# A change to a kernel

A Trainium2 kernel in Tile. Each change is traced through the code before it is run; then its result is given, and at the end why.

## The inputs

From the reference program:

~~~python
D_MODEL = 1024
BATCH = 1
SEQ = 128
DEPTH = 2
DEC_BATCH = 1
DEC_SEQ = 1024
PAST_LEN = 128
GRID_W = 64
HEAD_DIM = 64
CONV_CH = D_MODEL // 4
CONV_K = 31
ATTN_W = (D_MODEL - CONV_CH) // 2
GQA_HEADS = ATTN_W // HEAD_DIM
GQA_KV_HEADS = GQA_HEADS // 3
GQA_GROUP = GQA_HEADS // GQA_KV_HEADS
NA_HEADS = ATTN_W // HEAD_DIM
D_FF = 4 * D_MODEL
NA_WIN_R = 8
NA_WIN_C = 16
NA_CB = 16
NA_KC = NA_CB + NA_WIN_C
Q_BLOCK = 128
ROPE_THETA = 10000.0
EPS = 1e-6
NEG_INF = -1e30
kernel_name = 'hybrid_conv_gqa_natten_prefix_dit'
_drawn_inputs = setup_inputs
def setup_inputs(seed: int = 0) -> dict:
    key = jax.random.key(seed)
    ks = jax.random.split(key, 32)
    f32 = jnp.float32
    nrm = lambda k, shape, s: jax.random.normal(k, shape, f32) * s
    D = D_MODEL
    in_w = 2 * CONV_CH + (GQA_HEADS + 2 * GQA_KV_HEADS) * HEAD_DIM + 3 * NA_HEADS * HEAD_DIM
    return {
        'x_prompt': nrm(ks[0], (BATCH, SEQ, D), 1.0),
        'x_sample': nrm(ks[1], (DEC_BATCH, DEC_SEQ, D), 1.0),
        'cache_attn_k': nrm(ks[2], (DEC_BATCH, DEPTH, PAST_LEN, GQA_KV_HEADS, HEAD_DIM), 1.0),
        'cache_attn_v': nrm(ks[3], (DEC_BATCH, DEPTH, PAST_LEN, GQA_KV_HEADS, HEAD_DIM), 1.0),
        'cache_na_k': nrm(ks[4], (DEC_BATCH, DEPTH, PAST_LEN, NA_HEADS, HEAD_DIM), 1.0),
        'cache_na_v': nrm(ks[5], (DEC_BATCH, DEPTH, PAST_LEN, NA_HEADS, HEAD_DIM), 1.0),
        'c': nrm(ks[6], (DEC_BATCH, D), 1.0),
        'c_ctx': nrm(ks[7], (D,), 1.0),
        'ada_w': nrm(ks[8], (DEPTH, D, 6 * D), 0.5 * D ** -0.5),
        'ada_b': nrm(ks[9], (DEPTH, 6 * D), 0.02),
        'norm1_g': 1.0 + nrm(ks[10], (DEPTH, D), 0.05),
        'norm2_g': 1.0 + nrm(ks[11], (DEPTH, D), 0.05),
        'w_in': nrm(ks[12], (DEPTH, D, in_w), D ** -0.5),
        'conv_dw_w': nrm(ks[13], (DEPTH, CONV_K, CONV_CH), CONV_K ** -0.5),
        'conv_dw_b': nrm(ks[14], (DEPTH, CONV_CH), 0.02),
        'conv_ln_g': 1.0 + nrm(ks[15], (DEPTH, CONV_CH), 0.05),
        'conv_ln_b': nrm(ks[16], (DEPTH, CONV_CH), 0.02),
        'attn_q_g': 1.0 + nrm(ks[17], (DEPTH, HEAD_DIM), 0.05),
        'attn_k_g': 1.0 + nrm(ks[18], (DEPTH, HEAD_DIM), 0.05),
        'na_q_g': 1.0 + nrm(ks[19], (DEPTH, HEAD_DIM), 0.05),
        'na_k_g': 1.0 + nrm(ks[20], (DEPTH, HEAD_DIM), 0.05),
        'na_rpb': nrm(ks[21], (DEPTH, NA_HEADS, 2 * NA_WIN_R - 1, 2 * NA_WIN_C - 1), 0.5),
        'w_out': nrm(ks[22], (DEPTH, D, D), D ** -0.5),
        'mlp_w1': nrm(ks[23], (DEPTH, D, D_FF), D ** -0.5),
        'mlp_w2': nrm(ks[24], (DEPTH, D_FF, D), D_FF ** -0.5),
    }
def setup_inputs(seed=0):
    import zlib
    import numpy as np
    out = dict(_drawn_inputs(seed))
    spreads = {}
    factors = {'cache_attn_k': 8.0,
     'cache_attn_v': 8.0,
     'cache_na_k': 4.127,
     'cache_na_v': 3.272,
     'conv_dw_b': 8.0,
     'conv_ln_g': 7.632,
     'conv_ln_b': 8.0,
     'attn_q_g': 8.0,
     'na_q_g': 8.0,
     'na_rpb': 45.872}
    for name, (base, spread) in spreads.items():
        noise = np.random.default_rng([zlib.crc32(name.encode()), seed]).standard_normal(out[name].shape)
        drawn = base * np.exp(spread * noise) if base else spread * noise
        out[name] = __import__('jax').numpy.asarray(drawn.astype(out[name].dtype))
    for name, factor in factors.items():
        out[name] = (out[name] * factor).astype(out[name].dtype)
    return out
~~~

## The kernel

This version passes the check below. Parts that the changes do not touch are left out, as marked.

~~~python
from contextlib import ExitStack
from functools import partial
from itertools import chain
import numpy as np
import concourse.bass as bass
import concourse.tile as tile
from concourse import mybir
from concourse._compat import with_exitstack
from concourse.masks import make_identity
F32 = mybir.dt.float32
F32R = mybir.dt.float32r
ACTF = mybir.ActivationFunctionType
ALU = mybir.AluOpType
AX = mybir.AxisListType
D = 1024
NS = 1024
NP = 128
NT = NS + NP
KT = D // 128
DEPTH = 2
CONV_K = 31
DH = 64
EPS = 1e-6
NEG = -1e30
# ... lines 25 to 31 stand in the diff
CW = NS + 15 + NP
STEPS = {"A5": 1, "VN": 3}
NORM_WAYS = "vmpvmpvm"
def f32(ap):
    return ap.bitcast(F32)
@with_exitstack
def hybrid_step(ctx, tc, I, O, depth=DEPTH):
    nc = tc.nc
    pers = ctx.enter_context(tc.tile_pool(name="pers", bufs=1))
    dram = ctx.enter_context(tc.tile_pool(name="dram", bufs=1, space=bass.MemoryType.DRAM))
# ... lines 42 to 46 left out
        return f"{p}{count[0]}"
    def S(shape, dt=F32, n="s"):
        return pers.tile([128] + list(shape), dt, tag="S", bufs=N_S, name=nm(n))
    def T(shape, dt=F32, n="t"):
        return pers.tile([128] + list(shape), dt, tag="T", bufs=N_T, name=nm(n))
    def U(shape, dt=F32, n="u"):
        return pers.tile([128] + list(shape), dt, tag="U", bufs=N_U, name=nm(n))
    def V(shape, n="v"):
        return pers.tile([128] + list(shape), F32, tag="V", bufs=24, name=nm(n))
    def h_views():
        out, o = {}, 0
        for si in range(3):
            n = SEGS[si][1]
            out[si] = tuple(HA[:, o + x * KT * n:o + (x + 1) * KT * n].rearrange("p (k c) -> p k c", k=KT) for x in range(2))
            o += 2 * KT * n
        return out
    def c_block(x, kt):
        return HA.rearrange("p (r x k c) -> p x k r c", r=2, x=2, k=KT)[:, x, kt]
    def c_put(si, kt, o, n):
        if si < 2:
            return tuple(c_block(x, kt)[:, si, o:o + n] for x in range(2)) + ((lambda a: a),)
        return tuple(c_block(x, kt)[:, :, 512:HT] for x in range(2)) + ((lambda a: a.rearrange("p (r c) -> p r c", r=2)),)
    def P(n="ps"):
        return psum.tile([128, 512], F32, tag="p", bufs=8, name=nm(n))
    mm = nc.tensor.matmul
    def act(out, in_, func, scale=1.0, bias=0.0, **k):
        nc.scalar.activation(out=out, in_=in_, func=func, scale=scale, bias=bias, **k)
    def acopy(out, in_):
        nc.scalar.copy(out, in_)
    def tt(out, a, b, op, eng=None):
        (eng or nc.vector).tensor_tensor(out=out, in0=a, in1=b, op=op)
    def stt(out, a, s, b, op0, op1):
        nc.vector.scalar_tensor_tensor(out=out, in0=a, scalar=s, in1=b, op0=op0, op1=op1)
    def ts(out, a, s1, op0, s2=None, op1=None):
        k = {} if op1 is None else {"op1": op1}
        nc.vector.tensor_scalar(out=out, in0=a, scalar1=s1, scalar2=s2, op0=op0, **k)
# ... lines 83 to 86 left out
    HA, HF = (nc.alloc_sbuf_tensor_at(n, [128, 16 * NT], dt, offset=ARENA)[:, :] for n, dt in (("HA", F32R), ("HF", F32)))
    silc = pers.tile([128, KT, 2], F32, name="silc")
    vecs, gains, mod, A1, A2 = {}, {}, {}, {}, {}
    for l in range(depth):
        vecs[l] = pers.tile([128, 132], F32, name=f"vecs{l}")
        mod[l] = pers.tile([128, 2, 48], F32, name=f"mod{l}")
        A1[l] = pers.tile([128, 2, KT], F32, name=f"A1_{l}")
# ... lines 94 to 99 stand in the diff
        return vecs[l][:, 0:48]
    def n1g(l):
        return vecs[l][:, 48:56]
    def n2g(l):
        return vecs[l][:, 56:64]
    def dww(l, j, k):
# ... lines 106 to 108 left out
    def load(out, in_, eng=None):
        (eng or nc.sync).dma_start(out=out, in_=in_)
    stores = []
    def store(out, in_):
        stores.append([3, out, in_])
    def flush(every=False):
        for x in stores:
            x[0] -= 1
        while stores and (every or stores[0][0] <= 0):
            _, out, in_ = stores.pop(0)
            load(out, in_)
    def split(raw, hi, lo, eng=None):
        acopy(hi, raw)
        tt(lo, raw, f32(hi), ALU.subtract, eng)
    def rsq_start(q, y, m):
        act(y, q, ACTF.Ln, scale=1.0 / m, bias=eps)
        act(y, y, ACTF.Exp, scale=-0.5)
    def rsq_end(q, y, t, m):
        stt(t, y, -0.5 / m, y, ALU.mult, ALU.mult)
        stt(t, q, EPS * m, t, ALU.add, ALU.mult)
        stt(y, t, 1.5, y, ALU.add, ALU.mult)
    def sigmoid_of(dst, src):
        ts(dst, src, -1.0, ALU.mult, 44.0, ALU.min)
        sigmoid_end(dst)
    def sigmoid_end(dst):
        act(dst, dst, ACTF.Exp)
        act(dst, dst, ACTF.Ln, bias=ones[:, 0:1])
        act(dst, dst, ACTF.Exp, scale=-1.0)
    def modulation(l, groups, first=False):
        todo = [(r, k) for r in groups for k in range(KT)]
        ready = []
        def fetch():
            if todo:
                r, k = todo.pop(0)
                cols = slice(r * 2048, (r + 1) * 2048)
                if first:
                    if k % 2 == 0:
                        o = {0: 0, 2: 12288, 4: 4096, 6: 8192}[k]
                        aw = HF[:, o:o + 4096].rearrange("p (a b) -> p a b", a=2)
# ... lines 148 to 156 left out
        for _ in range(6 if first else 1):
# ... lines 158 to 195 left out
    def modulation_beside(l, rs):
        todo = [(r, k, b) for r in rs for k in range(KT) for b in range(2)]
        ready = []
        def fetch():
            if todo:
                r, k, b = todo.pop(0)
                aw = T([512], n="aw")
                c = r * 1024 + b * 512
                load(aw, I["ada_w"][l, k * 128:(k + 1) * 128, c:c + 512])
                ready.append(aw)
# ... lines 206 to 208 left out
        for r in rs:
            acc = [T([2, 256], n="macc") for _ in range(4)]
            for k in range(KT):
                for b in range(2):
                    aw = ready.pop(0)
                    for j in range(2):
                        x = aw[:, j * 256:(j + 1) * 256]
                        for s in range(2):
                            a = acc[2 * b + j][:, s, :]
                            if k == 0:
                                ts(a, x, silc[:, k, s:s + 1], ALU.mult)
                            else:
                                stt(a, x, silc[:, k, s:s + 1], a, ALU.mult, ALU.add)
# ... lines 222 to 225 left out
            for _ in range(3):
                yield
            for j in range(4):
                mm(ps[32 * j:32 * j + 1, :], ones[:, 0:1], acc[j].rearrange("p s c -> p (s c)"), start=True, stop=True)
            mt = T([512], n="mt")
# ... lines 231 to 236 left out
            for s in range(2):
                tt(mod[l][:, s, r * 8:(r + 1) * 8].rearrange("p (j b) -> p j b", j=4), ptv[:, s, :, :, 0],
                   ada_b(l)[:, r * 8:(r + 1) * 8].rearrange("p (j b) -> p j b", j=4), ALU.add)
                if r in (1, 4):
                    a, g = ((A1, n1g), (A2, n2g))[r == 4]
                    stt(a[l][:, s, :], mod[l][:, s, r * 8:(r + 1) * 8], 1.0, g(l), ALU.add, ALU.mult)
            yield
    def xs(k, si):
        return X[k][:, si, 0:512] if si < 2 else X[k][:, :, 512:HT] if si == 2 else X[k][:, si - 3, 512:HT]
# ... lines 246 to 254 stand in the diff
            if len(self.acc) < 2:
                a = room([self.n], n="nacc")
                act(like(self.si, a), x, ACTF.Square)
                self.acc.append(a)
# ... lines 259 to 265 stand in the diff
            ps = P("psn")
            mm(ps[:, 0:self.n], ones, self.acc[0], start=True, stop=True)
            room = T if self.n > 128 else U
            y = room([self.n], n="rstd")
            rsq_start(ps[:, 0:self.n], y, D)
            yield
            rsq_end(ps[:, 0:self.n], y, room([self.n], n="nt"), D)
            self.rstd_all = y
            self.acc = None
    def norm_out(parts, hi, lo):
        late = None
        for k in range(KT):
            way, jobs, c = NORM_WAYS[k], [], 0
            for si, rb, A, B in parts:
                n = SEGS[si][1]
                t = (T if n > 128 else U)([n], n="nx")
                jobs.append((t, hi[:, k, c:c + n], lo[:, k, c:c + n], xs(k, si), rb, A[:, k:k + 1], B[:, k:k + 1], partial(like, si)))
                c += n
            for t, _, _, x, rb, a, _, see in jobs:
                if way == "p":
                    tt(see(t), x, see(rb), ALU.mult, nc.gpsimd)
                else:
                    stt(see(t), x, a, see(rb), ALU.mult, ALU.mult)
            if late is not None:
                late()
            for t, h, _, _, _, a, b, _ in jobs:
                act(h if way == "v" else t, t, ACTF.Identity, scale=a if way == "p" else 1.0, bias=b)
                if way != "v":
                    acopy(h, t)
            def late(way=way, jobs=jobs):
                for t, h, l, _, _, _, b, _ in jobs:
                    if way == "v":
                        stt(l, t, b, f32(h), ALU.add, ALU.subtract)
                    else:
                        tt(l, t, f32(h), ALU.subtract, nc.gpsimd)
            if k == KT - 1:
                late()
            if k % 2:
                yield
    def run(g):
        for _ in g:
            pass
    def together(*gs):
        for _ in zip(*gs):
            yield
        for g in gs:
            run(g)
    def x_in(si, xt, nrm):
# ... lines 314 to 322 left out
    def prologue(pr):
# ... lines 324 to 344 left out
        norms = [Norm(si) for si in range(3)]
# ... lines 346 to 356 left out
        for _ in range(4):
            next(m0)
        gs = [nrm.rstd() for nrm in norms]
        for _ in range(2):
# ... lines 361 to 363 left out
        for _ in range(2):
            next(m0)
        pr.prep(nc.gpsimd)
        for _ in range(2):
# ... lines 368 to 390 left out
    def head_stats(x, nt):
        n = nt * (x.shape[2] // 64)
        sq = T([nt, x.shape[2]], n="sq")
# ... lines 394 to 408 left out
        L = Layer()
        L.l, L.unit, L.step, L.prepared, L.tabs = l, -1, -1, False, None
        L.dd = {c: dram.tile([128, 9, n * 128], F32, name=f"dd{c}_{l}")
                for c, n in (("A0", 4), ("A1", 4), ("A2", 2), ("A3", 4), ("A4", 4), ("A5", 2))}
        L.dv = {c: dram.tile([128, 9, n * 64], F32, name=f"dv{c}_{l}") for c, n in (("A2", 2), ("A5", 2), ("VN", 4))}
# ... lines 414 to 441 left out
    def post_rope(L, c, t, nt, xn, o):
        parts = [(0, 4, 0)] if c == "A0" else [(0, 2, 0), (128, 2, 1)]
# ... lines 444 to 459 left out
    def post(L, c, t, nt, ps):
        x = ps[:, 0:nt * 256].rearrange("p (t c) -> p t c", t=nt)
        o = T([nt, 256], n="o")
        lo, hi = slice(0, 128), slice(128, 256)
# ... lines 464 to 498 left out
    def tok_group(L, t, nt, w):
        ps = P("pst")
        for u in range(nt):
            o = ps[:, u * 256:(u + 1) * 256]
            for k in range(KT):
                hi, lo = stat(L, t + u, k)
# ... lines 505 to 510 left out
        ps = P("psf")
# ... lines 512 to 519 left out
    def conv_tap(L, j, k):
        cin, acc = L.cin[j], L.acc[j]
# ... lines 522 to 546 left out
    class Projection:
        def __init__(self, L):
            self.L = L
            self.seq = [(c, i) for c in ORDER for i in range(2)]
            self.raws = []
            self.w = {c: [] for c in ORDER}
        def fetch(self):
            if self.seq:
                c, i = self.seq.pop(0)
                raw = S([4, 256], n="wr")
# ... lines 557 to 562 left out
        def prep(self, eng=None):
            if self.raws:
                c, raw = self.raws.pop(0)
                hi, lo = S([4, 256], F32R, n="wh"), S([4, 256], F32R, n="wl")
# ... lines 567 to 571 left out
        def weights(self, c):
# ... lines 573 to 579 left out
        while si not in L.ready:
            next(pre, None)
    def conv_in(L, pr, pre, fill):
        L.cin, L.acc, w = [None, None], [None, None], [None, None]
# ... lines 584 to 592 left out
        for si in range(2):
# ... lines 594 to 621 left out
        L.tabs = next(L.tabs)
# ... lines 623 to 635 left out
    def project(L, pr, pre, fill):
# ... lines 637 to 639 left out
        for c in ORDER[2:]:
            for g, (t, nt) in enumerate(GROUPS):
# ... lines 642 to 644 left out
                two = post(L, c, t, nt, ps)
# ... lines 646 to 662 left out
        L.h = None
        flush(True)
    def conv_all(L):
        yield from conv_taps(L)
        l = L.l
        L.cin = None
        for si, o, n in OFFS:
# ... lines 670 to 675 left out
            for j in range(2):
                a = L.acc[j][:, o:o + n]
                stt(a, ps[:, 0:n], -1.0 / 256.0, a, ALU.mult, ALU.add)
                sq = T([n], n="lsq")
# ... lines 680 to 708 left out
        for si, o, n in OFFS:
# ... lines 710 to 716 left out
        L.acc = None
# ... lines 718 to 720 left out
        ps = P("pstr")
# ... lines 722 to 728 left out
    def kv_load(L, kind, p, ck, cv):
# ... lines 730 to 741 left out
        src = L.dv["A2"] if kind == "ka" else L.dv["A5"] if p == 0 else L.dv["VN"][:, :, (p - 1) * 128:p * 128]
# ... lines 743 to 779 left out
        ps = trans4([t[:, i] for i in range(n)])
# ... lines 781 to 795 left out
    class Direct:
        def __init__(self, L, kt, si, o, kb):
            self.L, self.kt, self.si, self.o, self.kb = L, kt, si, o, kb
# ... lines 799 to 813 left out
        def scores_na(self, qs, t, bias):
# ... lines 815 to 828 left out
            for j in range(2):
# ... lines 830 to 840 left out
                parts = [(p[:, 0:na], pa[:, 0:na], bf[:, d0 * 64:d0 * 64 + na]),
# ... lines 842 to 865 left out
        def transposes(self):
# ... lines 867 to 874 left out
            for g, jobs in enumerate(groups):
# ... lines 876 to 880 left out
                for x, (j, i) in enumerate(jobs):
                    o, n, _ = self.blocks[i]
# ... lines 883 to 911 left out
    def gqa(L):
# ... lines 913 to 981 left out
        def end(u, acc, R):
# ... lines 983 to 996 left out
            chi, clo, _ = c_put(si, 2 + p, 0, 512)
# ... lines 998 to 1007 left out
        ending, late = iter(()), None
        for u, (p, si) in enumerate(units):
# ... lines 1010 to 1012 left out
            acc = P("psacc")
            R = S([2, 512], n="R")
# ... lines 1015 to 1026 left out
            for kt in range(9):
# ... lines 1028 to 1039 left out
                late = partial(pv, kt, acc, pt, kbs, R, pts)
# ... lines 1041 to 1048 left out
        L.pend = ending
# ... lines 1050 to 1105 left out
        L.prepared = True
        yield
        steps = []
        for u, (p, si) in enumerate(units):
# ... lines 1110 to 1139 left out
    def attention(L, proj, fill, op, out):
# ... lines 1141 to 1151 left out
        for i, _ in enumerate(g):
            if i % 2:
                next(tail, None)
            next(fill, None)
            if L.unit == 5 and (not L.prepared or i in (6 * 18 - 5, 6 * 18 - 2)):
                next(n)
        run(tail)
        k = 0
        for _ in n:
            next(L.pend, None)
            next(fill, None)
            if L.step == 24:
                op.begin()
            if L.step > 25:
                for _ in range(2):
                    next(out)
        run(L.pend)
    class OutProj:
        def __init__(self, L):
            self.L = L
            self.raws, self.w = {}, {}
            self.next = 0
        def fetch(self):
            n, l = self.next, self.L.l
            if n < KT:
                X[n] = S([2, HT], n="X")
                load(X[n].rearrange("p t c -> p (t c)"), dx[l][:, n, :])
                r = S([KT, 128], n="wor")
                load(r, I["w_out"][l, :, n * 128:(n + 1) * 128].rearrange("(k p) n -> p k n", p=128))
                self.raws[n] = r
                self.next += 1
        def prep(self, n):
            if n in self.raws:
                self.w[n] = S([KT, 128], F32R, n="woh"), S([KT, 128], F32R, n="wol")
                split(self.raws.pop(n), *self.w[n])
# ... lines 1187 to 1190 left out
    def update(ps, x, g, n):
        stt(x[:, 0:HH], ps[0][:, 0:HH], g[:, 0, n:n + 1], x[:, 0:HH], ALU.mult, ALU.add)
        stt(x[:, HH:512], ps[1][:, 0:512 - HH], g[:, 0, n:n + 1], x[:, HH:512], ALU.mult, ALU.add)
        stt(x[:, 512:HT], ps[1][:, 512 - HH:HH], g[:, 1, n:n + 1], x[:, 512:HT], ALU.mult, ALU.add)
    def three(ps, wh, wl, bh, bl, start, stop):
        for z, (x, y) in enumerate(((wh, bh), (wh, bl), (wl, bh))):
            for h in range(2):
                mm(ps[h][:, 0:HH], x, y[:, h * HH:(h + 1) * HH], start=(start and z == 0), stop=(stop and z == 2), skip_group_check=True)
# ... lines 1199 to 1205 stand in the diff
                n, t = late.pop(0)
                load(dy[l][:, n, t * HT:(t + 1) * HT], X[n][:, t, :])
        def part(n, t):
            ps = [P("pso"), P("pso")]
            for k in range(KT):
                three(ps, w[n][0][:, k, :], w[n][1][:, k, :], c_block(0, k)[:, t, :], c_block(1, k)[:, t, :], k == 0, k == KT - 1)
                yield "begun"
            update(ps, X[n][:, t, :], g1, n)
            norms[t].add(n)
            norms[3 + t].add(n)
            keep()
            late.append((n, t))
            if t:
                w.pop(n)
        for n in range(KT):
            op.prep(n)
            if n == 0:
                yield from part(n, 0)
            op.prep(n + 1)
            if n:
                run(part(n, 0))
            op.fetch()
            if n < 4:
                run(part(n, 1))
        keep()
        g0 = norm2(L, 0, norms)
# ... lines 1232 to 1238 stand in the diff
        run(begin)
        run(g0)
        yield "rest"
        yield from norm2(L, 1, norms)
    OPS = ["B11", "B21", "B22", "T1", "T2", "T3", "T4"]
    ENDS = ("P2", "P4", "P3")
    PRODUCTS = {"P1": ("A11", "B11"), "P2": ("A12", "B21"), "P3": ("S4", "B22"), "P4": ("A22", "T4"),
                "P5": ("S1", "T1"), "P6": ("S2", "T2"), "P7": ("S3", "T3")}
    def ha(o, i, at=HA):
        return at[:, o + i * HT:o + (i + 1) * HT]
    def block(L, b, i):
        x = {"T1": (i, 0), "T3": (i, 1), "T4": (4 + i, 0), "B22": (4 + i, 1)}.get(b)
        lo = L.low[x[0]][:, x[1], :] if x else ha({"B11": 2304, "B21": 6912, "T2": 11520}[b], i)
        if b in ("T3", "T4"):
            return L.hi34[b][i // 2][:, i % 2, :], lo
        return ha({"B11": 0, "B21": 4608, "T2": 9216, "B22": 13824, "T1": 16128}[b], i), lo
    def norm2(L, t, norms):
        l = L.l
        gs = [norms[si].rstd() for si in (t, 3 + t)]
        for _ in range(3):
            for g in gs:
                next(g, None)
            yield
        def modulated(k):
            for s, si in enumerate((t, 3 + t)):
                x = xs(k, si)
                stt(x, x, A2[l][:, s, k:k + 1], norms[si].rstd_all, ALU.mult, ALU.mult)
# ... lines 1266 to 1302 stand in the diff
            self.raw, self.op = {}, {}
        def load1(self, g, names):
            for a in names:
                m, k = int(a[1]) - 1, int(a[2]) - 1
                r = T([4, 128], n="w1r")
                f = 2 * g + m
                load(r, I["mlp_w1"][self.l, k * 512:(k + 1) * 512, f * 128:(f + 1) * 128].rearrange("(k p) n -> p k n", p=128))
                self.raw[g, a] = r
        def sums1(self, g):
# ... lines 1312 to 1321 stand in the diff
            hi = T([4, 128], F32R, n="w1h")
            acopy(hi, r)
            lo = T([4, 128], F32R, n="w1l")
            tt(lo, r, f32(hi), ALU.subtract)
            self.op[g, a] = hi, lo
        def begin(self):
            self.load1(0, ("A11", "A12"))
            yield
            self.load1(1, ("A11", "A12"))
            self.split1(0, "A11")
            self.split1(0, "A12")
            yield
            self.split1(1, "A11")
            self.split1(1, "A12")
    def mlp(L, M, pre, fill, last):
        l = L.l
        g2 = mod[l][:, :, 40:48]
# ... lines 1339 to 1350 stand in the diff
            hi, lo = M.op.pop((g, a))
            for i in range(4):
                bh, bl = block(L, b, i)
                three(ps, hi[:, i, :], lo[:, i, :], bh, bl, begins and i == 0, i == 3 and p in ENDS)
            taken(g, p, ps)
# ... lines 1356 to 1414 stand in the diff
            g, p = seq[x]
            a = PRODUCTS[p][0]
            if (g, a) in M.op:
# ... lines 1418 to 1447 stand in the diff
                    continue
                steps += [(q, p, gi, (0, 1, 2, 3)) for gi in range(8)]
        early = len(steps)
# ... lines 1451 to 1470 stand in the diff
                    load(e, hd[l][OPS.index(PRODUCTS[p][1]), 8 * q + gi:8 * q + gi + 2].rearrange("g p c -> p g c"))
                    inputs[x], inputs[x + 1] = e[:, 0, :], e[:, 1, :]
        def ready2(x):
            if x >= len(steps) or x in weights:
                return
            q, p, gi, ns = steps[x]
            e = inputs.pop(x)
# ... lines 1478 to 1536 stand in the diff
            fetch(x + 4)
            if x < 8:
                X[x] = S([2, HT], n="X")
                load(X[x].rearrange("p t c -> p (t c)"), dy[l][:, x, :])
# ... lines 1541 to 1547 stand in the diff
            for j, n in enumerate(ns):
# ... lines 1549 to 1565 stand in the diff
        o, n = SEGS[si]
        def tokens(x, i):
            if si < 2:
                return x[:, i * 128:(i + 1) * 128]
            u = U([128], n="yu")
            nc.gpsimd.tensor_copy(like(2, u), x)
            return u
        for hh in halves:
            for i in range(n // 128):
                ps = P("psy")
                for k in range(4):
                    nc.tensor.transpose(ps[:, k * 128:(k + 1) * 128], tokens(xs(hh * 4 + k, si), i), ident)
                y = T([512], n="yo")
                (nc.scalar.copy if i % 2 else nc.vector.tensor_copy)(y, ps)
                dst = O["y_prompt"] if si == 2 else O["y_sample"][o + i * 128:o + (i + 1) * 128]
                load(dst[:, hh * 512:(hh + 1) * 512], y)
                yield
    def norm1(L, si, nrm, known=False):
        l = L.l
        if not known:
            yield from nrm.rstd()
        rb = nrm.rstd_all
        L.h = h_views()
        s = 0 if si < 2 else 1
        yield from norm_out([(si, rb, A1[l][:, s], mod[l][:, s, 0:8])], *L.h[si])
        L.ready.add(si)
    def spill(l, t):
        for k in range(KT):
            load(dx[l][:, k, t * HT:(t + 1) * HT], X[k][:, t, :])
    def send(g, x):
        try:
            g.send(x)
        except StopIteration:
            pass
    def begin_layer(l):
        L = make_layer(l)
        L.h, L.ready = {}, set()
        return L
    with tc.manual_schedule():
        L = begin_layer(0)
        pr = Projection(L)
        pre = prologue(pr)
        next(pre)
        fill = modulation(0, [1, 2])
        for l in range(depth):
            last = l == depth - 1
            op, M = OutProj(L), Mlp(l)
            out = out_proj(L, op, M)
            attention(L, project(L, pr, pre, fill), fill, op, out)
            run(fill)
            while next(out) == "begun":
                pass
# ... lines 1618 to 1627 stand in the diff
                nrm = Norm(0)
                for k in range(KT):
                    nrm.add(k)
                    if k % 2:
                        yield
                rstd = nrm.rstd()
# ... lines 1634 to 1642 left out
                run(rstd)
                yield
                for _ in norm1(N, 0, nrm, True):
                    yield
                    yield
                spill(N.l, 0)
                for _ in range(2):
# ... lines 1650 to 1658 stand in the diff
                for r in rstds:
                    next(r)
                yield
                spill(N.l, 1)
                for r in rstds:
                    next(r)
                yield
                for r in rstds:
                    run(r)
                yield from together(norm1(N, 2, norms[1], True), norm1(N, 1, norms[0], True))
            send(m, start())
            pre = rest_next()
            fill = modulation(l + 1, [1, 2])
            L = N
def _layout(x):
# ... lines 1674 to 1678 left out
    cc = np.stack([x["c"].reshape(KT, 128).T, x["c_ctx"].reshape(KT, 128).T], axis=2)
# ... lines 1680 to 1689 left out
    for a, p in enumerate((t // 64, t % 64)):
# ... lines 1691 to 1748 left out
~~~

## The check

Each version is built for the chip and then run in the instruction-level simulator with its race detector on. The run must end, and the outputs must be finite and agree with the reference within bounds. A version can fail by a data race, a semaphore race, a deadlock, NaN or inf, wrong values, a read of memory that it has not written, or a refusal by the build. The simulator fills memory that was never written with NaN and refuses most reads of bytes that still belong to an earlier tile. Tile gives a tile its slot at its first write; tiles of one tag take their slots in the order in which the code first writes them, while other ready work may be reordered; a deadlock over slots is found when the kernel is built.

## Change 1, to the kernel above

~~~diff
--- before.py
+++ after.py
@@ -25,7 +25,7 @@
 SEGS = [(0, 512), (512, 512), (1024, 128), (1024, 64), (1088, 64)]
 HT, HH = 576, 288
 ARENA = 229344 - 64 * NT
-EARLY = 3
+EARLY = 8
 POOL_TAPS = 22
 GPOOL = 6
 SCAN = 12
@@ -94,6 +94,7 @@
         A2[l] = pers.tile([128, 2, KT], F32, name=f"A2_{l}")
     dx = [dram.tile([128, KT, NT], F32, name=f"dx{l}") for l in range(depth)]
     dy = [dram.tile([128, KT, NT], F32, name=f"dy{l}") for l in range(depth)]
+    sd = [dram.tile([EARLY, 128, 2 * HT], F32, name=f"sd{l}") for l in range(depth)]
     hd = [dram.tile([7, 16, 128, HT], F32, name=f"hd{l}") for l in range(depth)]
     X = {}
     def ada_b(l):
@@ -246,9 +247,9 @@
     def like(si, a):
         return a.rearrange("p (r c) -> p r c", r=2) if si == 2 else a
     class Norm:
-        def __init__(self, si):
+        def __init__(self, si, engines=(nc.gpsimd, nc.vector)):
             self.si, self.n = si, SEGS[si][1]
-            self.acc = []
+            self.acc, self.engines = [], engines
         def add(self, k):
             x = xs(k, self.si)
             room = T if self.n > 128 else U
@@ -259,7 +260,7 @@
             else:
                 sq = room([self.n], n="nsq")
                 act(like(self.si, sq), x, ACTF.Square)
-                tt(self.acc[k % 2], self.acc[k % 2], sq, ALU.add, nc.vector if k % 2 else nc.gpsimd)
+                tt(self.acc[k % 2], self.acc[k % 2], sq, ALU.add, self.engines[k % 2])
         def rstd(self):
             tt(self.acc[0], self.acc[0], self.acc[1], ALU.add)
             yield
@@ -1199,7 +1200,7 @@
     def out_proj(L, op, M):
         l = L.l
         g1 = mod[l][:, :, 16:24]
-        norms = {si: Norm(si) for si in (0, 3, 1, 4)}
+        norms = {si: Norm(si, (nc.vector, nc.vector)) for si in (0, 3, 1, 4)}
         w, late = op.w, []
         def keep():
             while late:
@@ -1232,7 +1233,7 @@
         begin = M.begin()
         for n in range(4, KT):
             for k, _ in enumerate(part(n, 1)):
-                if k in (3, 7):
+                if k in (1, 4, 6):
                     next(g0, None)
             next(begin, None)
         keep()
@@ -1266,37 +1267,44 @@
             for s, si in enumerate((t, 3 + t)):
                 x = xs(k, si)
                 act(x, x, ACTF.Identity, bias=mod[l][:, s, 24 + k:25 + k])
-        def parts(b, i, src, eng=None):
+        late = []
+        def parts(b, i, src):
             hi, lo = block(L, b, i)
             acopy(hi, src)
-            tt(lo, src, f32(hi), ALU.subtract, eng)
+            if late:
+                late.pop()()
+            late.append(partial(tt, lo, src, f32(hi), ALU.subtract))
         if t == 0:
             for i in range(4):
                 for b, k in (("B11", i), ("B21", 4 + i)):
                     modulated(k)
-                    parts(b, i, X[k][:, 0, :], nc.gpsimd if k > 3 else None)
-                yield
+                    parts(b, i, X[k][:, 0, :])
+                    yield
+            late.pop()()
             return
         L.hi34 = {b: [S([2, HT], F32R, n="hi34") for _ in range(2)] for b in ("T3", "T4")}
+        modulated(0)
+        modulated(4)
         for i in range(4):
-            modulated(i)
-            modulated(4 + i)
+            if i < 3:
+                modulated(i + 1)
+                modulated(5 + i)
+                yield
             x1, x2, y1, y2 = X[i][:, 0, :], X[i][:, 1, :], X[4 + i][:, 0, :], X[4 + i][:, 1, :]
-            hi, lo = block(L, "T2", i)
             raw = ha(11520, i, HF)
             tt(x1, x2, x1, ALU.subtract)
             tt(raw, y2, x1, ALU.subtract)
-            acopy(hi, raw)
-            tt(x2, y2, x2, ALU.subtract, nc.gpsimd)
-            tt(y1, y1, raw, ALU.subtract, nc.gpsimd)
-            tt(lo, raw, f32(hi), ALU.subtract)
+            parts("T2", i, raw)
+            tt(x2, y2, x2, ALU.subtract)
+            tt(y1, y1, raw, ALU.subtract)
             yield
         L.low = {}
         for k in range(KT):
             L.low[k] = S([2, HT], F32R, n="low")
             for u, b in enumerate(("T1", "T3") if k < 4 else ("T4", "B22")):
-                parts(b, k % 4, X[k][:, u, :], nc.gpsimd if u else None)
-            yield
+                parts(b, k % 4, X[k][:, u, :])
+            yield
+        late.pop()()
     class Mlp:
         def __init__(self, l):
             self.l = l
@@ -1312,10 +1320,10 @@
             r = {a: self.raw[g, a] for a in ("A11", "A12", "A21", "A22")}
             for s in ("S1", "S2", "S4"):
                 self.raw[g, s] = r[s] = T([4, 128], n="w1" + s)
-            tt(r["S1"], r["A21"], r["A22"], ALU.add, nc.gpsimd)
-            tt(r["S2"], r["S1"], r["A11"], ALU.subtract, nc.gpsimd)
+            tt(r["S1"], r["A21"], r["A22"], ALU.add)
+            tt(r["S2"], r["S1"], r["A11"], ALU.subtract)
             tt(r["A21"], r["A11"], r["A21"], ALU.subtract)
-            tt(r["S4"], r["A12"], r["S2"], ALU.subtract, nc.gpsimd)
+            tt(r["S4"], r["A12"], r["S2"], ALU.subtract)
             self.raw[g, "S3"] = self.raw.pop((g, "A21"))
         def split1(self, g, a):
             r = self.raw.pop((g, a))
@@ -1339,12 +1347,22 @@
         banks, ev, stores = {}, {}, []
         def keep(n=0):
             while len(stores) > n:
-                b, g, x = stores.pop(0)
-                load(hd[l][OPS.index(b), g], x)
+                load(*stores.pop(0))
+        region = {"A12": 0, "A11": 4096, "A21": 8192, "A22": 12288}
+        def w2(b, gi):
+            return HF[:, region[b] + gi * 512:region[b] + (gi + 1) * 512]
+        def load2(b, q, gi):
+            m, k = int(b[1]) - 1, int(b[2]) - 1
+            f = 2 * (8 * q + gi) + k
+            load(w2(b, gi), I["mlp_w2"][l, f * 128:(f + 1) * 128, m * 512:(m + 1) * 512])
+        def chain_of(g, p):
+            if p in ("P5", "P3"):
+                return "c"
+            return ("a" if p in ("P1", "P2") else "b") if g < EARLY else "d" if p == "P2" else "a"
         def product(g, p):
             a, b = PRODUCTS[p]
-            chain = {"P1": "a", "P2": "a", "P5": "c", "P3": "c"}.get(p, "b")
-            begins = p in ("P1", "P6", "P5")
+            chain = chain_of(g, p)
+            begins = (g, chain) not in banks
             if begins:
                 banks[g, chain] = [P("ps" + chain), P("ps" + chain)]
             ps = banks[g, chain]
@@ -1356,59 +1374,82 @@
             if p in ENDS:
                 del banks[g, chain]
         def squared(x):
-            stt(x, x, 0.0, x, ALU.max, ALU.mult)
+            act(x, x, ACTF.Relu)
+            act(x, x, ACTF.Square)
         def taken(g, p, ps):
+            early = g < EARLY
             if p == "P1":
                 ev[g] = [S([2, HT], n="ev")]
             if p == "P6":
                 ev[g].append(S([2, HT], n="ev"))
-            s1, h11 = ev[g][0][:, 0, :], ev[g][0][:, 1, :]
-            u2 = u3 = None
-            if len(ev[g]) > 1:
-                u2, u3 = ev[g][1][:, 0, :], ev[g][1][:, 1, :]
+            e1 = ev[g][0]
+            e2 = ev[g][1] if len(ev[g]) > 1 else e1
+            s1, h11 = e1[:, 0, :], e1[:, 1 if early else 0, :]
+            u2, u3 = (e2[:, 0, :], e2[:, 1, :]) if early else (e1[:, 1, :], e2[:, 0, :])
+            h21 = s1 if early else e2[:, 1, :]
             for h in range(2):
                 c = slice(h * HH, (h + 1) * HH)
                 x = ps[h][:, 0:HH]
-                if p == "P1":
-                    acopy(s1[:, c], x)
-                elif p == "P2":
-                    act(h11[:, c], x, ACTF.Relu)
-                    tt(h11[:, c], x, h11[:, c], ALU.mult)
+                to = {"P1": s1, "P2": h11, "P6": u2, "P5": u3, "P7": u3, "P3": u2, "P4": h21}[p][:, c]
+                if p in ("P1", "P5") or p == "P6" and not early:
+                    acopy(to, x)
+                elif p == ("P2" if early else "P4"):
+                    act(to, x, ACTF.Relu)
+                    tt(to, x, to, ALU.mult)
                 else:
-                    o, i = {"P6": (u2, s1), "P7": (u3, s1), "P5": (u3, u3), "P4": (s1, s1), "P3": (u2, u2)}[p]
-                    tt(o[:, c], x, i[:, c], ALU.add)
+                    tt(to, x, (s1[:, c] if p == "P6" else to), ALU.add)
             if p == "P2":
-                stores.append(("B11", g, h11))
-            elif p == "P5":
+                if early:
+                    stores.append((sd[l][g], e1.rearrange("p a c -> p (a c)")))
+                else:
+                    squared(h11)
+                stores.append((hd[l][0, g], h11))
+                if early:
+                    del ev[g]
+            elif p == "P7":
+                if early:
+                    tt(u3, u3, s1, ALU.add)
                 squared(u3)
-                stores.append(("B22", g, u3))
-            elif p == "P4":
-                squared(s1)
-                stores.append(("B21", g, s1))
+                stores.append((hd[l][2, g], u3))
             elif p == "P3":
                 squared(u2)
+            elif p == "P4":
+                if early:
+                    squared(h21)
+                stores.append((hd[l][1, g], h21))
                 e3, e4 = S([2, HT], n="ev"), S([2, HT], n="ev")
-                for o, x, y, b in ((e3[:, 0, :], u2, h11, "T1"), (e3[:, 1, :], u3, e3[:, 0, :], "T2"),
-                                   (e4[:, 0, :], u3, u2, "T3"), (e4[:, 1, :], s1, e3[:, 1, :], "T4")):
-                    tt(o, x, y, ALU.subtract, nc.gpsimd)
-                    stores.append((b, g, o))
+                for b, o, x, y in ((3, e3[:, 0, :], u2, h11), (4, e3[:, 1, :], u3, e3[:, 0, :]),
+                                   (5, e4[:, 0, :], u3, u2), (6, e4[:, 1, :], h21, e3[:, 1, :])):
+                    tt(o, x, y, ALU.subtract)
+                    stores.append((hd[l][b, g], o))
                 del ev[g]
+        def again(g):
+            e = S([2, HT], n="ev")
+            load(e.rearrange("p a c -> p (a c)"), sd[l][g])
+            ev[g] = [e]
         NG = 16
         M.load1(2, ("A11", "A12"))
-        seq = [(0, "P1"), (1, "P1"), (0, "P2"), (2, "P1"), (1, "P2"), (2, "P2")]
-        for x in range(len(seq)):
-            if x == 1:
-                M.split1(2, "A11")
-                M.split1(2, "A12")
-            product(*seq[x])
-            for _ in range(2):
+        seq = [(g, p) for g in range(EARLY) for p in ("P1", "P2")]
+        for x, (g, p) in enumerate(seq):
+            if p == "P1":
+                if g + 2 < EARLY:
+                    M.split1(g + 2, "A11")
+                    M.split1(g + 2, "A12")
+                if g + 3 < EARLY:
+                    M.load1(g + 3, ("A11", "A12"))
+                if g == EARLY - 2:
+                    M.load1(0, ("A11", "A21", "A22", "A12"))
+            product(g, p)
+            keep(2)
+            next(pre, None)
+            if x % 4 == 3:
                 next(pre, None)
-            if x == 2:
-                M.load1(0, ("A11", "A21", "A22", "A12"))
-            if x == 4:
+            if x == len(seq) - 2:
                 M.sums1(0)
-        seq = [(g, p) for g in range(EARLY) for p in ("P6", "P7", "P5", "P4", "P3")]
-        seq += [(g, p) for g in range(EARLY, NG) for p in ("P1", "P6", "P2", "P7", "P5", "P4", "P3")]
+        keep()
+        again(0)
+        seq = [(g, p) for g in range(EARLY) for p in ("P6", "P5", "P7", "P3", "P4")]
+        seq += [(g, p) for g in range(EARLY, NG) for p in ("P1", "P2", "P6", "P5", "P7", "P3", "P4")]
         def prepare(x):
             if x >= len(seq):
                 return
@@ -1418,30 +1459,29 @@
                 return
             if (g, "S4") not in M.raw and (g, "S2") not in M.op and p in ("P1", "P6"):
                 M.sums1(g)
+            if p in ("P1", "P6") and g < EARLY:
+                for b in ("A11", "A12"):
+                    M.raw.pop((g, b), None)
             M.split1(g, a)
         prepare(0)
         run(pre)
         for x, (g, p) in enumerate(seq):
             if p == ("P6" if g < EARLY else "P2") and g + 1 < NG:
-                for a in ("A11", "A12"):
-                    if g + 1 < EARLY:
-                        M.raw.pop((g + 1, a), None)
                 M.load1(g + 1, ("A11", "A21", "A22", "A12"))
+            if p == "P7" and g + 1 < EARLY:
+                again(g + 1)
             prepare(x + 1)
             prepare(x + 2)
             product(g, p)
             keep(3)
-            next(fill, None)
+            if x % 2:
+                next(fill, None)
+            if g == NG - 1 and p != "P1":
+                for j in {"P2": (0, 1, 2, 3), "P6": (4, 5), "P5": (6, 7), "P7": (8, 9, 10), "P3": (11, 12, 13), "P4": (14, 15)}[p]:
+                    load2("A12" if j < 8 else "A11", 0, j % 8)
         run(fill)
-        region = {"A11": 0, "A22": 4096, "A21": 8192, "A12": 12288}
-        def w2(b, gi):
-            return HF[:, region[b] + gi * 512:region[b] + (gi + 1) * 512]
-        def load2(b, q, gi):
-            m, k = int(b[1]) - 1, int(b[2]) - 1
-            f = 2 * (8 * q + gi) + k
-            load(w2(b, gi), I["mlp_w2"][l, f * 128:(f + 1) * 128, m * 512:(m + 1) * 512])
         steps = []
-        order = ("P1", "P2", "P6", "P7", "P4", "P5", "P3")
+        order = ("P2", "P1", "P6", "P7", "P4", "P5", "P3")
         for q in range(2):
             for p in order:
                 if (q, p) in ((1, "P5"), (1, "P3")):
@@ -1451,20 +1491,16 @@
         for half in ((0, 1), (2, 3)):
             for p in ("P5", "P3"):
                 steps += [(1, p, gi, half) for gi in range(8)]
-        inputs, weights, E, later = {}, {}, {}, []
+        inputs, weights = {}, {}
         def fetch(x):
             if x < len(steps):
                 q, p, gi, ns = steps[x]
-                if p == "P1" and q == 0:
-                    load2("A11", q, gi)
-                    if gi % 2:
-                        for j in (gi - 1, gi):
-                            load2("A12", q, j)
-                            load2("A21", q, j)
-                            load2("A22", q, j)
+                if q == 0 and p == "P2":
+                    load2("A21", q, gi)
+                    load2("A22", q, gi)
                 if q == 0 and p in ("P4", "P5", "P3"):
                     load2({"P4": "A11", "P5": "A22", "P3": "A21"}[p], 1, gi)
-                if q == 1 and p == "P1":
+                if q == 1 and p == "P2":
                     load2("A12", 1, gi)
                 if gi % 2 == 0:
                     e = S([2, HT], n="ti")
@@ -1478,59 +1514,32 @@
             two = S([2, HT], F32R, n="ts")
             hi, lo = two[:, 0, :], two[:, 1, :]
             acopy(hi, e)
-            tt(lo, e, f32(hi), ALU.subtract)
             c = slice(ns[0] * 128, (ns[-1] + 1) * 128)
             n = len(ns) * 128
-            r = {"P1": "A11", "P2": "A12", "P7": "A11", "P4": "A22", "P5": "A21", "P3": "A12"}.get(p)
-            if r:
-                src = w2(r, gi)[:, c]
+            a11, a12, a21, a22 = (w2(y, gi) for y in ("A11", "A12", "A21", "A22"))
+            if p == "P6":
+                src = T([512], n="w2s")
+                tt(src, a22, a11, ALU.subtract)
             else:
-                src = T([512], n="w2s")
-                tt(src, w2("A22", gi), w2("A11", gi), ALU.subtract, nc.gpsimd)
-                a = w2("A12", gi)
-                tt(a, a, src, ALU.subtract, nc.gpsimd)
+                src = {"P1": a11, "P2": a12, "P7": a11, "P4": a22, "P5": a21, "P3": a12}[p][:, c]
             wh, wl = T([n], F32R, n="w2h"), T([n], F32R, n="w2l")
             acopy(wh, src)
+            tt(lo, e, f32(hi), ALU.subtract)
             tt(wl, src, f32(wh), ALU.subtract)
-            if p == "P2":
-                a, b, d = (w2(y, gi) for y in ("A11", "A21", "A22"))
-                tt(a, a, b, ALU.subtract, nc.gpsimd)
-                tt(b, b, d, ALU.add, nc.gpsimd)
+            if p == "P1":
+                tt(a11, a11, a21, ALU.subtract)
+                tt(a21, a21, a22, ALU.add)
+            elif p == "P6":
+                tt(a12, a12, src, ALU.subtract)
             weights[x] = wh, wl, hi, lo
-        def add_from(x, src, n):
-            def go():
-                for s, c in enumerate((slice(0, 512), slice(512, HT))):
-                    stt(x[:, c], src[:, c], g2[:, s, n:n + 1], x[:, c], ALU.mult, ALU.add)
-            return go
-        def taken2(p, n, ps):
-            if p == "P1":
-                if n % 2 == 0:
-                    E[n // 2] = S([2, HT], n="e1")
-                e = E[n // 2][:, n % 2, :]
-                for h in range(2):
-                    (nc.scalar.copy if n % 2 else nc.vector.tensor_copy)(e[:, h * HH:(h + 1) * HH], ps[h][:, 0:HH])
-                for m, t in ((n, 1), (n + 4, 0), (n + 4, 1)):
-                    later.append(add_from(X[m][:, t, :], e, m))
-                return
-            m, t = {"P2": (n, 0), "P6": (n, 1), "P7": (n + 4, 1), "P4": (n + 4, 0), "P5": (n + 4, 1), "P3": (n, 1)}[p]
-            if n % 2 == 0 or p in ENDS:
-                update(ps, X[m][:, t, :], g2, m)
-            else:
-                if n == 1:
-                    E["x"] = S([2, HT], n="ex")
-                e = E["x"][:, n // 2, :]
-                for h in range(2):
-                    acopy(e[:, h * HH:(h + 1) * HH], ps[h][:, 0:HH])
-                later.append(add_from(X[m][:, t, :], e, m))
+        TO = {"P2": (0, 0), "P1": (0, 0), "P6": (0, 1), "P7": (4, 1), "P4": (4, 0), "P5": (4, 1), "P3": (0, 1)}
         tail = None
         for x in range(4):
             fetch(x)
         chain = None
         for x, (q, p, gi, ns) in enumerate(steps):
+            M.late = x - early
             if x == early:
-                while later:
-                    later.pop(0)()
-                keep()
                 tail = yield
             if x == 0:
                 keep()
@@ -1541,7 +1550,7 @@
             ready2(x)
             ready2(x + 1)
             ready2(x + 2)
-            begins = gi == 0 and p in ("P1", "P6", "P5")
+            begins = gi == 0 and p in ("P2", "P1", "P5")
             if begins:
                 chain = {n: [P("ps2"), P("ps2")] for n in ns}
             wh, wl, hi, lo = weights.pop(x)
@@ -1549,17 +1558,12 @@
                 c = slice(j * 128, (j + 1) * 128)
                 three(chain[n], wh[:, c], wl[:, c], hi, lo, begins, gi == 7 and p in ENDS)
                 if gi == 7:
-                    taken2(p, n, chain[n])
+                    m, t = TO[p]
+                    update(chain[n], X[n + m][:, t, :], g2, n + m)
             if gi == 7 and p in ENDS:
                 chain = None
-            if gi != 7:
-                for _ in range(2):
-                    if later:
-                        later.pop(0)()
             if tail is not None:
                 next(tail, None)
-        while later:
-            later.pop(0)()
         if tail is not None:
             run(tail)
     def put(si, halves=(0, 1)):
@@ -1618,10 +1622,16 @@
             m = mlp(L, M, out, iter(()) if last else modulation_beside(l + 1, (0, 1)), last)
             next(m)
             if last:
-                send(m, put(0))
-                run(put(2))
-                run(put(1))
+                def upper():
+                    while M.late < 25:
+                        yield
+                    yield from put(1, (1,))
+                    yield from put(2, (1,))
+                send(m, chain(put(0), upper()))
+                run(put(1, (0,)))
+                run(put(2, (0,)))
                 break
+            norms = Norm(1, (nc.vector, nc.vector)), Norm(2, (nc.vector, nc.vector))
             N = begin_layer(l + 1)
             pr = Projection(N)
             def start():
@@ -1650,9 +1660,14 @@
                     pr.prep(nc.gpsimd)
                     yield
                 pr.fetch()
+                while M.late < 17:
+                    yield
+                for k in (4, 5, 0, 1):
+                    for nrm in norms:
+                        nrm.add(k)
+                    yield
             def rest_next():
-                norms = Norm(1), Norm(2)
-                for k in (4, 5, 6, 7, 0, 1, 2, 3):
+                for k in (6, 7, 2, 3):
                     for nrm in norms:
                         nrm.add(k)
                 rstds = [nrm.rstd() for nrm in norms]
~~~

### Trace

1. The diff in order:
- `EARLY = 8`; a new DRAM tile `sd`, [8, 128, 1152] per layer.
- `Norm` takes `engines`; `out_proj` and the next layer's norms put both sums on the vector engine.
- `g0` advances at k in (1, 4, 6).
- `norm2`: low halves deferred through `late`, modulation one step ahead, gpsimd work moved to vector.
- `sums1`: vector instead of gpsimd.
- MLP first half: `chain_of`, new `taken`, spill and reload through `sd` and `again`, products reordered, `load2` begun inside g = 15.
- `region` in the arena becomes A12 0, A11 4096, A21 8192, A22 12288 (formerly A11, A22, A21, A12).
- MLP second half: P2 before P1, `update` straight from PSUM, `E` and `later` removed.
- Tail: `M.late`, `upper()`, norm sums of segments 1 and 2 begun in `start()`.

2. `Norm`: the default pair (gpsimd, vector) indexed by `k % 2` equals the old expression. The order 4, 5, 0, 1, 6, 7, 2, 3 creates `acc` at k = 4 and 5 and alternates afterwards. Closed.

3. `norm2`, t = 0: does a deferred `tt(lo, src, f32(hi))` read X after something changes it? Each is popped at the next `parts`, the last by `late.pop()()`, and `run(g0)` comes before `"rest"`. For t = 1, modulation covers 0, 4, then 1, 5, then 2, 6, then 3, 7, once each. `raw = ha(11520, i, HF)` shares bytes with the low half of T2. `tt(y1, y1, raw)` comes before the next `parts` call, and so before `lo` overwrites `raw`. Closed by that order.

4. Early products: for g < 8, P1 and P2 share chain "a". `s1` holds P1, and `h11` holds relu squared of P1+P2. P2 queues the `sd` store and the `hd` store. `keep(2)` leaves one group's two stores pending, so about two `ev` tiles live together, where three lived before. `again(g)` reloads the 1152 columns under the same layout: `s1` first, `h11` second. Every `sd[l][g]` is stored by the `keep()` before `again(0)`.

5. Early continuation: chain "b" accumulates P6, P7, P4. Then `u2` is s1+P6; `u3` is P5, then P5+P6+P7, then plus s1; P4 adds s1 into `h21`, which is s1's storage, after its last other use. `u2` gains P5+P3 from chain "c". These are the four Winograd sums. For g >= 8, chain "a" holds P1+P6+P7+P4 and P2 sits alone in "d": h11 = P1+P2, u2 = P1+P6, u3 = P5+(P1+P6+P7), and h21 is the whole chain. Correct. The live banks are "a" with "d", later "a" with "c", four of eight.

6. Weight tiles: begin splits g = 0 and 1; at P1 of g the loop splits g + 2 and loads g + 3, stopping at 7. At g = 0 this makes 12 split tiles and 2 raw ones, 14 of tag T. `N_T` is left out, so no total is formed. In the main loop, at P2 of g >= 8, there are up to 8 raw tiles, 4 split tiles and 2 new ones, also 14, before `fill`'s tiles. The early count does not exceed that one.

7. Early `load2` at g = 15: does it overwrite live blocks? After P2 it fills A12 at columns 0 to 2047; B11 (0 to 4607) was consumed by P1. P6 and P5 complete A12 up to 4095. From P7 on, A11 fills 4096 to 8191, inside B11's end and B21, both consumed. A21 and A22, from 8192, are loaded in `fetch` after all products. The first half is safe.

8. Second-half arithmetic: P2 is its own chain, `begins` on P2 and ends on P2. P1 begins the chain of P6, P7, P4, and P5 that of P3. `TO` gives X[n] of token half 0 P2+P1; X[n] of half 1 (P1+P6)+(P5+P3); X[n+4] of half 1 (P1+P6+P7)+P5; X[n+4] of half 0 the full chain. Correct. At P1, `a11` is split before `a11 -= a21`; `a21 += a22` follows; P6 forms a22-a11 and subtracts it from a12. The A21 and A22 loads come at P2's fetches, eight steps earlier. The q = 1 reloads follow the last q = 0 use: A11 is fetched four steps ahead of P4, when P7 of the same gi has been split. Closed.

9. Tail timing: `early` begins 32 steps: P5 and P3 for ns (0, 1) at late 0 to 15, then P5 and P3 for (2, 3) at 16 to 31. X[4..7] of half 1 is final at late 23, so `upper()` at 25 reads finished values. X[0], X[1], X[4], X[5] are final at 15, so the norm sums at 17 are right. `run(tail)` sees `M.late` = 31, so neither wait spins. `chain(put(0), upper())` names the itertools import, since the `chain` variables are local to other functions.

10. Who else uses the arena during the tail? `HA` and `HF` are allocated at the same `offset=ARENA` with 4-byte elements, so equal column numbers mean equal bytes. In layer 0, `start()` runs `norm1(N, 0, nrm, True)`, which sets `L.h = h_views()` and writes `L.h[0]`. With n = 512 and KT = 8, `h_views` gives segment 0 its high half at columns 0 to 4095 and its low half at 4096 to 8191.

11. Which weights are still needed then? The tail holds P5, which reads a21, and P3, which reads a12: `"P5": a21, "P3": a12`. Under the old map these stood at 8192 to 16383, and A11 and A22, finished by then, stood under segment 0's views. Under the new map A21 stays at 8192, but A12 is at 0 to 4095. The high half of `h` for k occupies k\*512 to (k+1)\*512, exactly the bytes of `w2("A12", k)`.

12. Do the writes come before the reads? `start()` advances once per step. Four yields belong to `nrm.add`; then come the statistics, with some lines left out, then `for _ in norm1(...): yield; yield`. `norm_out` yields four times, so the normalisation takes about eight steps. The new wait `while M.late < 17` stands after this and after `spill(N.l, 0)`, which fits a normalisation planned for about late 8 to 18. P3 for ns (2, 3) is split by `ready2(x + 2)` from late 22 to 29, and only there are columns 256 to 511 of each A12 block taken.

13. Could anything preserve A12? It is loaded for q = 1 only at the P2 fetches and changed at P6; no line copies it before the tail. Split tiles cover at most steps x to x + 2. The number of hidden yields could shift the overwrite, but each `ready2` of the second P3 half would have to precede `norm_out`'s write of the same block for the bytes to survive.

14. What does the overwrite look like? Both sides are initialised arena bytes, not pool tiles, so no NaN or stale-tile refusal follows. If the overlap is ordered in issue order, P3 multiplies its input by normalised activations of order one where weights of about 1/64 belong. X[2] and X[3] of half 1, and perhaps X[0] and X[1], are wrong, and layer 1 carries that to the outputs. If the two names were not ordered, a data race would be reported instead; the existing HF-to-HA reuse in `norm2` depends on such ordering.

15. The arithmetic, the spill and the tail waits hold. The fault met is the new `region`: A12 lies where the next layer's segment 0 is normalised while P3 still reads A12. The forecast is finite wrong values, with a data race the lesser alternative.

Verdict before the run: it gives wrong values (chance of passing: 8 in 100).

### Result

The version read memory that it had not written, or went out of bounds.

~~~text
RuntimeError: Attempt to read data for sbuf tensor HF_68 (id: 11) accessed memory that's potentially conflicting with
  - HA_67 (line 87, id: 10)
~~~

## Trying a fix

Steps 11 and 12 found this fault. `HF_68` and `HA_67` are the two names of the arena, allocated on the same bytes by line 87. The refused read is most likely P3's read of an A12 block through `HF` after segment 0's high half was written through `HA`. A12 must lie above column 8191.

~~~diff
--- before.py
+++ after.py
@@ -1349,5 +1349,5 @@
             while len(stores) > n:
                 load(*stores.pop(0))
-        region = {"A12": 0, "A11": 4096, "A21": 8192, "A22": 12288}
+        region = {"A11": 0, "A22": 4096, "A12": 8192, "A21": 12288}
         def w2(b, gi):
             return HF[:, region[b] + gi * 512:region[b] + (gi + 1) * 512]
@@ -1479,5 +1479,5 @@
             if g == NG - 1 and p != "P1":
                 for j in {"P2": (0, 1, 2, 3), "P6": (4, 5), "P5": (6, 7), "P7": (8, 9, 10), "P3": (11, 12, 13), "P4": (14, 15)}[p]:
-                    load2("A12" if j < 8 else "A11", 0, j % 8)
+                    load2("A11" if j < 8 else "A12", 0, j % 8)
         run(fill)
         steps = []
~~~

The tail reads only A12 and A21, now at columns 8192 to 16383, clear of segment 0's views. Both early prefetches stay: A11 fills 0 to 4095 after P1 and P2, and A12 fills 8192 to 12287 from P7 on, after B21 and T2 were consumed. A21 and A22 still arrive after all products. Tile counts are unchanged. The remaining risk is a later race or value fault that this refusal hid. Chance of passing: 85 in 100.

The patched version passed the check.

The run confirms that the order of the regions was the fault. It does not show which read was refused, and the patched version was not run on a chip. The patch cures the fault and keeps all 16 early blocks, with A11 now ahead of A12. "A12 must lie above column 8191" is too strong: that holds only while `h_views` starts segment 0 at column 0 and segment 0 is normalised before P3's last read of A12. A later normalisation of segment 0 was not tried. The two hunks were tested only together.

## Why change 1 failed

The rule comes from the check: most reads are refused where the bytes still belong to another tensor, here one that wrote them later under the arena's other name. The kernel before the change ran the same early normalisation; A11 and A22, finished by then, lay at 0 to 8191, with A21 and A12 above. How many steps pass before the early normalisation writes rests partly on the left-out lines 1634 to 1642. Where those writes come before P3's reads, a chip would be harmed by the code (not run): P3 would multiply by activations where weights belong.

The trace in hindsight. Steps 10 to 13 reached the cause; step 14 gave it the wrong kind of failure, and step 15 and the verdict repeat it. It says "Both sides are initialised arena bytes, not pool tiles, so no NaN or stale-tile refusal follows", assuming that the refusal covers pool tiles only. The run shows it applied to two tensors from `alloc_sbuf_tensor_at`.

The printed code gave a hint. A value written through `HA` is read back as `f32(hi)`, a bitcast of the same tensor, although `HF` names the same bytes. In `norm2` the T2 `raw` is written and read through `HF` before `lo` goes through `HA`. Step 14 took that reuse as evidence of ordering only; it never crosses names on a read, whereas P3's read of A12 does.

Step 1 is too wide in one place, without effect on the result: only the next layer's norms of segments 1 and 2 move both sums to the vector engine, while `nrm = Norm(0)` in `start()` keeps the default pair.

To carry over. When a change moves regions within an arena that two tensor names share, list which region each later writer covers while the other name still has reads to come. In this simulator most such reads across names are refused as another tensor's memory before wrong values can be compared.
